# A change to a kernel

A Trainium2 kernel in raw Bass for eight cores. Each change is traced through the code before it is run; then its result is given, and at the end why.

## The inputs

From the reference program:

~~~python
D_MODEL = 1024
BATCH = 8
SEQ = 2048
DEPTH = 1
DEC_BATCH = 128
DEC_SEQ = 8
PAST_LEN = 16384
PAGE_SIZE = 128
D_A = D_MODEL
D_B = D_MODEL
K_A = 3
K_B = 31
PLE_DIM = 256
EPS = 1e-6
LN_EPS = 1e-5
SPLITS = [D_A, 2 * D_A, 3 * D_A, 4 * D_A,
          4 * D_A + D_B, 4 * D_A + 2 * D_B, 4 * D_A + 3 * D_B,
          4 * D_A + 3 * D_B + D_MODEL]
D_IN = 4 * D_A + 3 * D_B + 2 * D_MODEL
kernel_name = "hybrid_shortconv_conformer_conv_decoder_step"
def setup_inputs(seed: int = 0) -> dict:
    key = jax.random.key(seed)
    ks = jax.random.split(key, 24)
    f32 = jnp.float32
    def nrm(k, shape, scale):
        return jax.random.normal(k, shape, f32) * scale
    return {
        "x_prompt": nrm(ks[0], (BATCH, SEQ, D_MODEL), 1.0),
        "x_sample": nrm(ks[1], (DEC_BATCH, DEC_SEQ, D_MODEL), 1.0),
        "state_conv_a": nrm(ks[2], (DEPTH, DEC_BATCH, K_A - 1, D_A), 1.0),
        "state_conv_b": nrm(ks[3], (DEPTH, DEC_BATCH, K_B - 1, D_B), 0.5),
        "p_prompt": nrm(ks[4], (DEPTH, BATCH, SEQ, PLE_DIM), 1.0),
        "p_sample": nrm(ks[5], (DEPTH, DEC_BATCH, DEC_SEQ, PLE_DIM), 1.0),
        "g_mix": 1.0 + nrm(ks[6], (DEPTH, D_MODEL), 0.02),
        "w_in": nrm(ks[7], (DEPTH, D_MODEL, D_IN), D_MODEL ** -0.5),
        "w_conv_a": nrm(ks[8], (DEPTH, K_A, D_A), K_A ** -0.5),
        "w_out_a": nrm(ks[9], (DEPTH, D_A, D_MODEL), D_A ** -0.5),
        "w_conv_b": nrm(ks[10], (DEPTH, K_B, D_B), K_B ** -0.5),
        "b_conv_b": nrm(ks[11], (DEPTH, D_B), 0.02),
        "ln_g": 1.0 + nrm(ks[12], (DEPTH, D_B), 0.02),
        "ln_b": nrm(ks[13], (DEPTH, D_B), 0.02),
        "w_out_b": nrm(ks[14], (DEPTH, D_B, D_MODEL), D_B ** -0.5),
        "w_o": nrm(ks[15], (DEPTH, D_MODEL, D_MODEL), D_MODEL ** -0.5),
        "w_pe": nrm(ks[16], (DEPTH, PLE_DIM, D_MODEL), PLE_DIM ** -0.5),
        "g_ple": 1.0 + nrm(ks[17], (DEPTH, D_MODEL), 0.02),
        "w_pg": nrm(ks[18], (DEPTH, D_MODEL, D_MODEL), D_MODEL ** -0.5),
        "g_final": 1.0 + nrm(ks[19], (D_MODEL,), 0.02),
    }
~~~

## The kernel

This version passes the check below. Parts that the changes do not touch are left out, as marked.

~~~python
import contextlib
import numpy as np
import concourse.bass as bass
import concourse.mybir as mybir
from concourse.bass_utils import run_bass_kernel_spmd
F32 = mybir.dt.float32
BF16 = mybir.dt.bfloat16
AF = mybir.ActivationFunctionType
ALU = mybir.AluOpType
D = 1024
NCH = 8
EPS = 1e-6
LN_EPS = 1e-5
NTOK = 2176
NTB = 1152
V_GMIX, V_GPLE, V_BCONV, V_BCONVS, V_LNG, V_LNB = 0, 8, 16, 24, 32, 40
V_WCA = 48
V_MA, V_MB = 72, 73
NV = 74
# ... lines 20 to 23 left out
NP = 512
# ... lines 25 to 37 left out
class Sched:
# ... lines 39 to 45 left out
    def add(self, eng, fn, reads=(), writes=(), dma=None):
        idx = len(self.ops)
        chan = eng if dma is None else ("dma", dma)
        writes = list(writes)
# ... lines 50 to 77 left out
        self.ops.append(dict(eng=eng, chan=chan, fn=fn, deps=keep, dma=dma, seq=seq,
                             signal=dma is not None))
# ... lines 80 to 82 left out
    def emit(self, final_wait_eng="sp"):
# ... lines 84 to 94 left out
        with contextlib.ExitStack() as st:
# ... lines 96 to 106 left out
            def run(engname, e):
                waited = {}
                for o in ops:
# ... lines 110 to 123 left out
                    if o["signal"]:
                        ins.then_inc(sems[o["chan"]], 16 if o["dma"] is not None else 1)
# ... lines 126 to 130 left out
            def _(e):
                run("pe", e)
            @block.scalar
            def _(e):
                run("act", e)
            @block.vector
            def _(e):
                run("dve", e)
            @block.gpsimd
            def _(e):
                run("pool", e)
            @block.sync
            def _(e):
# ... lines 144 to 147 left out
    def add(self, eng, fn, reads=(), writes=(), dma=None):
        return 0
def build_program():
# ... lines 151 to 176 left out
    lnd = [nc.dram_tensor(f"lnd{i}", [2, 2 * NP * b["wb"] // b["pb"]], F32).ap() for i, b in enumerate(BLOCKS)]
    wpgd = nc.dram_tensor("wpgd", [NCH, 128, D], BF16).ap()
    vsd = nc.dram_tensor("vsd", [NCH, 2, 128, WS], BF16).ap()
    with contextlib.ExitStack() as st:
        def sb(name, shape, dt):
            return st.enter_context(nc.sbuf_tensor("t_" + name, shape, dt))
        idb = sb("idb", [128, 128], BF16)
        onesf = sb("onesf", [128, 128], F32)
        vecs = sb("vecs", [128, NV], F32)
# ... lines 186 to 188 left out
        hista = sb("hista", [128, NCH, 32], F32)
        halo_s = sb("halo_s", [128, NCH, 2], F32)
        uT = sb("uT", [128, NCH, NTB], BF16)
# ... lines 192 to 194 left out
        NRING = 14
# ... lines 196 to 202 left out
        wpg_t = regb[:, 2 * D + 2 * NTB:(NCH + 2) * D + 2 * NTB].rearrange("p (k m) -> p k m", m=D)
# ... lines 204 to 210 left out
        gmix = vta.bitcast(F32)[:, 0:D]
        vt = [t[:, :, HV:WP] for t in vtf]
        vts = [vta[:, 4 * WP + 2 * WS * i:4 * WP + 2 * WS * (i + 1)].rearrange("p (s w) -> p s w", s=2)
               for i in range(2)]
        wdif = [[vta[:, 1536 * i + 512 * q:1536 * i + 512 * q + 512] for q in range(3)] for i in range(2)]
        sexts = sb("sexts", [128, 2, 80], F32)[:]
        NXS = 4
        xsa = sb("xs", [128, NXS * D], F32)
        xs = [xsa[:, D * i:D * i + D] for i in range(NXS)]
        SEXT0 = 6 * D
        mis = sb("mis", [128, SEXT0 + 4 * (1 + NP)], BF16)
        xn, xb = [[mis[:, 2 * D * q + D * i:2 * D * q + D * i + D] for i in range(2)] for q in range(2)]
        u2Ts = [mis[:, 4 * D + D * i:4 * D + D * i + D].rearrange("p (k t) -> p k t", t=128) for i in range(2)]
# ... lines 224 to 230 stand in the diff
        msq = sb("msq", [128, 64], F32)
        rsd = sb("rsd", [128, 64], F32)
        TW = 6 * D
        tmp = sb("tmp", [128, TW], F32)
        junk = tmp.bitcast(BF16)[:, 2 * TW - D:2 * TW]
        accs = sb("accs", [128, NTB], F32)
        accq = sb("accq", [128, NTB], F32)
        tas = [reg[:, NTB * i:NTB * (i + 1)] for i in range(NTA)] + [accs, accq]
        tan = [f"ta{i}" for i in range(NTA)] + ["accs", "accq"]
        vkeeps = [sb(f"vkeep{i}", [128, 2, 64], F32)[:] for i in range(3)]
        skeep = sb("skeep", [128, NCH, 34], F32)
        ps = st.enter_context(nc.psum_tensor("ps", [128, 8, 512], F32))
        psb = ps.bitcast(BF16)
        spans = {}
        def span(nm, region, a, b):
            spans.setdefault(nm, []).append((region, a, b))
        for i in range(NTA):
            span(f"ta{i}", "reg", 4 * NTB * i, 4 * NTB * (i + 1))
        for i in range(2):
            for q in range(8):
                span(f"R{i}_{q}", f"reg", 2 * RP * i, 2 * RP * (i + 1))
                span(f"Rs{i}_{q}", f"reg", 4 * RP + 2 * RS * i, 4 * RP + 2 * RS * (i + 1))
        for k in range(NCH):
            span(f"wpg{k}", "reg", 4 * D + 4 * NTB + 2 * D * k, 4 * D + 4 * NTB + 2 * D * (k + 1))
# ... lines 255 to 259 left out
        for k in range(NCH):
# ... lines 261 to 264 left out
            for u in range(2):
                span(f"ya{k}_{u}", f"y{k}", 0, 1)
            span(f"m{k}", f"y{k}", 0, 1)
            if k == 0:
                span("fz", "y0", 0, 1)
        for b in BLOCKS:
            w = 2 * b["wb"]
            for i in range(TW // w):
                span(f"tmp{w}_{i}", "tmp", w * i, w * i + w)
        for i, nm in enumerate(("A0", "A1", "B0", "B1")):
            for k in (2 * i, 2 * i + 1):
                span(nm, f"c{k}", 0, 2048)
        for i in range(2):
            span(f"xn{i}", "mis", 2 * D * i, 2 * D * i + 2 * D)
            span(f"xb{i}", "mis", 4 * D + 2 * D * i, 4 * D + 2 * D * i + 2 * D)
            span(f"u2T{i}", "mis", 8 * D + 2 * D * i, 8 * D + 2 * D * i + 2 * D)
            for h in range(2):
                span(f"xbh{i}{h}", "mis", 4 * D + 2 * D * i + D * h, 4 * D + 2 * D * i + D * h + D)
                span(f"u2h{i}{h}", "mis", 8 * D + 2 * D * i + D * h, 8 * D + 2 * D * i + D * h + D)
        for nm in ("sexth", "sext_0", "sext_1"):
            span(nm, "mis", 2 * SEXT0, 2 * SEXT0 + 8 * (1 + NP))
        for i, b in enumerate(BLOCKS):
            h = NP * b["wb"] // b["pb"]
            for q in range(3):
# ... lines 289 to 295 stand in the diff
            hw = NP * b["wb"] // b["pb"]
            for i in range((NXS * D - XT0) // hw):
                span(f"xt{hw}_{i}", "xsr", 4 * (XT0 + hw * i), 4 * (XT0 + hw * (i + 1)))
            if f"tmp{hw}_0" not in spans:
                for i in range(TW // hw):
                    span(f"tmp{hw}_{i}", "tmp", hw * i, hw * i + hw)
        span("junk", "tmp", TW - D // 2, TW)
        for i in range(2):
            for nm in (f"vt{i}_0", f"vt{i}_1", f"vt{i}z"):
                span(nm, "vt", 0, 8 * WP)
            for nm in (f"vts{i}h", f"vts{i}_0", f"vts{i}_1"):
                span(nm, "vt", 8 * WP + 4 * WS * i, 8 * WP + 4 * WS * (i + 1))
            for q in range(3):
                span(f"wd{i}{q}", "vt", 3072 * i + 1024 * q, 3072 * i + 1024 * q + 1024)
        span("gmix", "vt", 0, 4 * D)
        def meet(a, b):
            return any(r == q and a0 < b1 and b0 < a1 for r, a0, a1 in spans[a] for q, b0, b1 in spans[b])
        def kind(a):
            return a.split("_")[0] if a[:3] == "tmp" else a[:3].rstrip("0123456789_")
        for i in range(2):
            for h in range(2):
                span(f"Ah{i}{h}", f"c{2 * i + h}", 0, 2048)
                span(f"Bh{i}{h}", f"c{4 + 2 * i + h}", 0, 2048)
        alias = {a: [b for b in spans if kind(a) != kind(b) and meet(a, b)] for a in spans}
        def go(S, plan):
# ... lines 321 to 323 left out
            def palloc():
                p = pairs[pair_ctr[0] % len(pairs)]
                pair_ctr[0] += 1
                return 2 * p
            def pres(b):
                return [f"ps{b}", f"ps{b + 1}"]
            tmp_st = dict(k=0, w=0)
            def talloc():
                w = tmp_st["w"]
                k = tmp_st["k"] % (TW // w)
                tmp_st["k"] += 1
                return tmp[:, w * k:w * k + w], f"tmp{w}_{k}"
            BORDER = [7, 0, 1, 2, 3, 4, 5, 6]
            WL = plan or []
# ... lines 338 to 343 left out
            def pump(maxn=4):
                n = 0
                while n < maxn and wst["nl"] < len(WL) and wst["nl"] - NRING < wst["nd"]:
# ... lines 347 to 350 left out
                    src = wsrc(WL[t])
                    S.add("pool", lambda e, k=k, src=src: e.dma_start(out=ring[k][:, :], in_=src),
                          writes=[f"ring{k}"], dma=f"ring{k}")
            def wuse(nm, j, c0=0):
                t = len(used)
                used.append((nm, c0, j))
                if plan:
                    assert WL[t] == (nm, c0, j)
                    if t >= wst["nl"]:
                        pump(NRING)
                    assert t < wst["nl"] and t - NRING < wst["nd"]
                return t
# ... lines 363 to 377 left out
            def rms_stats(src_ap, src_res, half=False, sink=None):
                sap, sres = sink or (junk, "junk")
# ... lines 380 to 395 left out
            def sample_hist(j):
                S.add("pool", lambda e: e.dma_start(
                    out=vts[j % 2][:, :, 0:240], in_=sb_d[128 * j:128 * j + 128, :, :]),
                    writes=[f"vts{j % 2}h"], dma=f"vts{j % 2}")
# ... lines 400 to 458 left out
            def fill(nf):
# ... lines 460 to 462 left out
            def last_weights(nm, ks):
                t, src = {"wo": (wo_t, w_o), "wpe": (wpe_t, w_pe)}[nm]
# ... lines 465 to 520 left out
            def do_block(bi, blk):
                wb, pb = blk["wb"], blk["pb"]
                sw = wb - pb
                nb = NP // pb
                U = nb
# ... lines 526 to 531 left out
                nt = len(tiles)
# ... lines 533 to 541 left out
                def u_res(k, c0):
                    return [f"uT{t}" for t in range(c0 // 128, (c0 + wb + 127) // 128)]
                def pp(b):
                    return ps[:, b:b + 2, 0:wb]
                def rng(t, u):
                    return t[:, uw * u:uw * u + uw]
                def two(t):
                    return t[:, 0:uw].rearrange("p (s n) -> p s n", s=2)
                def proj(k_, u, src=None, res=None):
                    b = palloc()
                    mm8(b, k_, uT if src is None else src, u_res if res is None else res, u)
                    return b
                def pcols(a):
                    return a[:, :, 0:pb]
                def scols(a):
                    return a[:, :, pb:wb]
                def pph(a, u):
                    return a if U == 1 else a[:, u, :].rearrange("p (s n) -> p s n", s=2)
                def use_pairs(*p):
                    pairs[:] = p
                    pair_ctr[0] = 0
                pend_taps, pend_sums, pend_fin = [], [], []
                def flush(work):
                    while work:
                        work.pop(0)()
                def s2_proj(j):
                    kv, kg = wcol(4, j), wcol(5, j)
                    for u in range(U):
                        s2_unit(j, u, kv, kg)
                        if u == U - 1:
                            wdone(2)
                        if pend_taps:
                            pend_taps.pop(0)()
                    s2_out(j)
                def s2_unit(j, u, kv, kg):
# ... lines 577 to 587 stand in the diff
                        reads=pres(bv) + [tgr], writes=[f"vt{v}_{u}"])
                    if sw:
                        S.add("dve", lambda e, bv=bv, tg=tg, u=u: e.scalar_tensor_tensor(
                            out=vts[v][:, u, 240:304].rearrange("p (s n) -> p s n", s=2), in0=scols(two(tg)), scalar=1.0,
                            in1=scols(pp(bv)), op0=ALU.add, op1=ALU.mult),
                            reads=pres(bv) + [tgr], writes=[f"vts{v}_{u}"])
                        S.add("dve", lambda e, bv=bv, tg=tg, u=u: e.scalar_tensor_tensor(
                            out=vkeep[:, u, :].rearrange("p (s n) -> p s n", s=2), in0=scols(two(tg)), scalar=1.0,
                            in1=scols(pp(bv)), op0=ALU.add, op1=ALU.mult),
                            reads=pres(bv) + [tgr], writes=[f"{vn}{u}"])
                    if last:
                        S.add("dve", lambda e, bv=bv, tg=tg: e.scalar_tensor_tensor(
                            out=vkeep[:, :, 0:15], in0=two(tg)[:, :, NP - 15:NP], scalar=1.0,
                            in1=pp(bv)[:, :, NP - 15:NP], op0=ALU.add, op1=ALU.mult),
                            reads=pres(bv) + [tgr], writes=[f"{vn}{u}"])
                def s2_out(j):
                    v, vkeep, vn = j % 2, vkeeps[j % 3], f"vkeep{j % 3}_"
                    vres = [f"vt{v}_{u}" for u in range(U)]
                    kres = [f"{vn}{u}" for u in range(U)]
                    h0 = HV if bi else 0
                    S.add("sp", lambda e: e.dma_start(out=vd[bi][j, :, :, h0:].rearrange("s p w -> p s w"),
# ... lines 609 to 641 left out
                def s2_conv(j):
                    for _ in s2_conv_g(j):
                        pass
# ... lines 645 to 717 left out
                def ln_stats():
# ... lines 719 to 727 left out
                    tm, tv, ts = lt[0][:, 0:w], lt[0][:, w:2 * w], lt[0][:, 2 * w:4 * w]
                    tmr, tvr, tsr = lt[1][0] + "m", lt[1][0], lt[1][1]
# ... lines 730 to 754 left out
                def s3_chunk(j):
                    flush(pend_taps)
                    S.add("pool", lambda e: e.tensor_copy(out=sext[:, :, 0:1], in_=halo_s[:, j, :].unsqueeze(2)),
                          reads=[f"halo_s{j}"], writes=["sexth"])
                    if sw:
                        S.add("pool", lambda e: e.tensor_copy(
                            out=sexts[:, :, 0:16], in_=hista[:, j, :].rearrange("p (s w) -> p s w", s=2)),
                            reads=["hista"], writes=["sextsh"])
                    kh, kc = wcol(2, j), wcol(1, j)
                    for u in range(U):
                        s3_s(u, proj(kh, u), proj(kc, u))
                        if pend_sums:
                            pend_sums.pop(0)()
                    wdone(2)
                    if U == 1 and pend_sums:
                        pend_sums.pop(0)()
                    ts = [s3_taps(j, u) for u in range(U)] if j == NCH - 1 else None
                    kz, kb = wcol(3, j), wcol(0, j)
                    zs = [s3_z(u, proj(kz, u), proj(kb, u)) for u in range(U)]
                    wdone(2)
                    for u in range(U):
                        if ts is None:
                            pend_taps.append(lambda u=u: s3_gate(j, u, s3_taps(j, u), zs[u]))
                        else:
                            s3_gate(j, u, ts[u], zs[u])
# ... lines 780 to 789 stand in the diff
                    t, r = t0 or talloc()
                    t2 = two(t)
                    parts = [("", "h", pcols, sext[:, :, 0:NP], sext[:, :, 1:1 + NP])]
                    if sw:
                        parts.append(("s", "sh", scols, sexts[:, :, 0:64], sexts[:, :, 16:80]))
                    for (q, qh, cols, prev, cur) in parts:
                        rres = [f"sext{q}_{i}" for i in range(U)] + [f"sext{qh}", "vecs"]
                        o, rq = cols(t2), r + q
                        if t0 is None:
                            S.add("dve", lambda e, o=o, prev=prev: e.tensor_scalar(
                                out=o, in0=pph(prev, u), scalar1=wt[0], scalar2=None, op0=ALU.mult),
                                reads=rres, writes=[rq])
                        for p in ((0, 1) if U == 1 else (u,)):
                            src = prev[:, 1, :] if p == 0 else cur[:, 0, :]
                            if U == 1:
                                oo = o[:, p, :]
                            else:
                                oo, src = o, src.rearrange("p (s n) -> p s n", s=2)
                            S.add("dve", lambda e, oo=oo, src=src: e.scalar_tensor_tensor(
                                out=oo, in0=src, scalar=wt[1], in1=oo, op0=ALU.mult, op1=ALU.add),
                                reads=rres + [rq], writes=[rq])
                        S.add("dve", lambda e, o=o, cur=cur: e.scalar_tensor_tensor(
                            out=o, in0=pph(cur, u), scalar=wt[2], in1=o, op0=ALU.mult, op1=ALU.add),
                            reads=rres + [rq], writes=[rq])
                    return t2, r
                def s3_gate(j, u, t, z):
                    t2, r = t
                    S.add("dve", lambda e: e.tensor_tensor(
                        out=yaT[:, j, uw * u:uw * u + uw].rearrange("p (s n) -> p s n", s=2), in0=t2,
                        in1=two(z[0]), op=ALU.mult),
                        reads=[r, r + "s", z[1]], writes=[f"ya{j}_{u}", r, r + "s"])
                def s3_keep(j):
                    sres = [f"sext_{u}" for u in range(U)]
# ... lines 823 to 832 left out
                def s3_s(u, bh, bc):
                    th, thr = talloc()
                    S.add("act", lambda e: e.activation(out=two(th), in_=pp(bh), func=AF.Copy),
                          reads=pres(bh), writes=[thr])
                    S.add("dve", lambda e: e.tensor_tensor(out=pph(sext[:, :, 1:1 + NP], u), in0=pcols(pp(bc)),
                                                           in1=pcols(two(th)), op=ALU.mult),
                          reads=pres(bc) + [thr], writes=[f"sext_{u}"])
                    if sw:
                        S.add("dve", lambda e: e.tensor_tensor(out=pph(sexts[:, :, 16:80], u), in0=scols(pp(bc)),
                                                               in1=scols(two(th)), op=ALU.mult),
                              reads=pres(bc) + [thr], writes=[f"sexts_{u}"])
                def s3_z(u, bz, bb):
                    tz, tzr = talloc()
                    S.add("act", lambda e: e.activation(out=two(tz), in_=pp(bz), func=AF.Silu),
                          reads=pres(bz), writes=[tzr])
                    S.add("dve", lambda e: e.tensor_tensor(out=two(tz), in0=pp(bb), in1=two(tz), op=ALU.mult),
                          reads=pres(bb) + [tzr], writes=[tzr])
                    return tz, tzr
                hf = n
                own = [(tmp[:, hf * i:hf * i + 2 * hf], [f"tmp{hf}_{i}", f"tmp{hf}_{i + 1}"], 0)
                       for i in range(0, TW // hf - 1, 2)]
                ext = [(xsa[:, XT0 + hf * i:XT0 + hf * i + 2 * hf], [f"xt{hf}_{i}", f"xt{hf}_{i + 1}"], 1)
                       for i in range(0, (NXS * D - XT0) // hf - 1, 2)]
                pool = ext + own
                pst = dict(ext=True)
                def tget(stay=None):
                    ok = [i for i, t in enumerate(pool) if not (stay and t[2])]
                    return pool.pop(([i for i in ok if pool[i][2] == (stay is False)] or ok)[0])
                def tput(t):
                    if pst["ext"] or not t[2]:
                        pool.append(t)
                def tu(t, u):
                    return t[0][:, uw * u:uw * u + uw], t[1][u:u + 1] if U == 2 else t[1]
                def th(t, h, s):
# ... lines 867 to 880 stand in the diff
                    ca, cb = c0 if type(c0) is tuple else (c0, c0)
                    ta, tb = wuse("in", ja, ca), wuse("in", jb, cb)
                    ka, kb = ta % NRING, tb % NRING
                    i = gbuf[0] % 2
                    gbuf[0] += 1
                    d = (wdifx if ca != cb else wdif)[i]
                    ra, rb, rd = f"ring{ka}", f"ring{kb}", [f"w{'x' if ca != cb else 'd'}{i}{q}" for q in range(3)]
                    A, B = ring[ka], ring[kb]
                    for o, a, b, rs, w in ((d[0], B[:, 0:512], A[:, 0:512], [ra, rb], rd[0]),
                                           (d[1], B[:, 512:D], d[0], [rb, rd[0]], rd[1]),
                                           (B[:, 0:512], B[:, 512:D], B[:, 0:512], [rb], rb),
                                           (d[2], A[:, 512:D], d[1], [ra, rd[1]], rd[2])):
                        S.add("dve", lambda e, o=o, a=a, b=b: e.tensor_tensor(out=o, in0=a, in1=b, op=ALU.subtract),
                              reads=rs, writes=[w])
                    gw[c0, ja] = (ta, tb, ka, kb, d, rd)
                def ures(lo, hi):
                    return [f"uT{t}" for t in range(lo // 128, (hi + 127) // 128)]
                def g_pair(c0, ja, jb, evac, fill, mid):
                    ga, gb = tget(c0 == 8 or ja == 7), tget(c0 == 8 or jb == 7)
                    g_core((c0, ja), lambda s: th(gb, 1, s),
                           lambda w, h, s, src, sres: evac(*th((ga, gb)[w], h, s), src, sres), fill, mid)
                    return ga, gb
                def g_core(key, last_, evac, fill, mid, order=(1, 0)):
                    ta, tb, ka, kb, d, rd = gw.pop(key)
                    A, B, ra, rb = ring[ka], ring[kb], [f"ring{ka}"], [f"ring{kb}"]
                    X, C, Y = 0, 1, 2
                    def pt(b):
                        return ps[:, b, 0:wb]
                    def sub(s):
                        r1 = ures(wb * s, wb * s + wb)
                        r2 = ures(hf + wb * s, hf + wb * s + wb)
                        def prod(b, w, wr, src, sr, first):
                            for k in range(4):
                                S.add("pe", lambda e, k=k: e.matmul(
                                    pt(b), lhsT=w[:, 128 * k:128 * k + 128], rhs=src(k), start=first and k == 0,
                                    stop=k == 3, skip_group_check=True), reads=wr + sr, writes=[f"ps{b}"])
                        def ut(k0, c0_):
                            return lambda k: uT[:, k0 + k, c0_:c0_ + wb]
                        def su(q):
                            return lambda k: us[q][:, k, wb * s:wb * s + wb]
                        def copy(out, b, w):
                            S.add("act", lambda e: e.activation(out=out, in_=pt(b), func=AF.Copy),
                                  reads=[f"ps{b}"], writes=w)
                        v22, r22 = last_(s)
                        def plus(out, w):
                            S.add("dve", lambda e: e.tensor_tensor(out=out, in0=pt(X), in1=v22, op=ALU.add),
# ... lines 927 to 945 stand in the diff
                        for w in order:
                            evac(w, 1, s, *((v22, []) if w else (pt(C), [f"ps{C}"])))
                        fill()
                    for s in range(U):
                        sub(s)
# ... lines 951 to 1000 stand in the diff
                          reads=sres + ores, writes=ores)
                def halves(t_, src, res, u, b):
                    k_ = t_ % NRING
                    for si in range(2):
                        c0 = uw * u + wb * si
                        for q in range(2):
                            for k in range(4 * q, 4 * q + 4):
                                S.add("pe", lambda e, k=k, si=si, c0=c0: e.matmul(
                                    ps[:, b + si, 0:wb], lhsT=ring[k_][:, 128 * k:128 * k + 128],
                                    rhs=src[:, k, c0:c0 + wb], start=(k == 0), stop=(k == NCH - 1)),
                                    reads=[f"ring{k_}"] + res(k, c0), writes=[f"ps{b + si}"])
                            if (si, q) != (1, 1):
                                yield
                held = {}
                zs = [(j, u) for j in range(NCH) for u in range(U)]
                def cres(j, u):
                    return [f"c{j}_{u}"] if U == 2 else [f"c{j}_0", f"c{j}_1"]
# ... lines 1018 to 1025 left out
                def z_silu(i):
                    if i < len(zs):
                        j, u = zs[i]
                        c, r = rng(cbuf[:, j], u), cres(j, u)
                        S.add("act", lambda e: e.activation(out=c, in_=c, func=AF.Silu,
                                                            scale=vcol(V_LNG, j), bias=vcol(V_LNB, j)),
                              reads=r + ["vecs"], writes=r)
                def z_part(j, u):
# ... lines 1034 to 1036 left out
                    t_ = held["z", j]
# ... lines 1038 to 1060 left out
                tg, tah = {}, {}
                def gate_plain(j):
                    t_ = wuse("in", j, 7)
# ... lines 1064 to 1072 left out
                def gate_gen(j):
                    t_ = wuse("in", j, 7)
                    g = tget(False)
                    b = palloc()
                    yield from halves(t_, uT, u_res, 0, b)
                    o, r = tu(g, 0)
                    S.add("act", lambda e: e.activation(out=two(o), in_=pp(b), func=AF.Tanh, scale=0.5),
                          reads=pres(b), writes=r)
                    wfree(t_)
                    tg["a", j] = g
                def o_part(br, j, u):
                    src, sres = (yaT, "ya") if br == "a" else (cbufb, "yb")
# ... lines 1085 to 1089 left out
                    t_, g = held[br, j], tg[br, j]
# ... lines 1091 to 1150 left out
                def gates(br, c0, ja, jb, *parts, mids=()):
# ... lines 1152 to 1156 left out
                    def mid(end):
                        for _ in range(len(todo) if end else 1):
                            if todo:
                                todo.pop(0)()
# ... lines 1161 to 1201 left out
                def s6_B(ti):
                    sl = ti % 2
                    b = palloc()
                    for h in range(2):
# ... lines 1206 to 1210 left out
                        src = psb[:, b + h, 0:512].rearrange("p (k t) -> p k t", t=128)
# ... lines 1212 to 1217 left out
                def s6_C(ti, split=False):
                    sl = ti % 2
                    be, bg = palloc(), palloc()
                    if ti < nt - 1:
                        be, bg = bg, be
# ... lines 1223 to 1238 left out
                    if split:
                        for h in range(2):
                            S.add("act", lambda e, h=h: e.activation(out=B2[:, h], in_=ps[:, bg + h, :], func=AF.Tanh,
                                                                     scale=rs2_ap),
# ... lines 1243 to 1273 left out
                def s6_last(ti):
# ... lines 1275 to 1279 left out
                    for h in range(2):
                        rb = f"Bh{sl}{h}"
# ... lines 1282 to 1313 left out
                if bi == 0:
# ... lines 1315 to 1364 left out
                    s2_ev(1, 0, 4, 6)
# ... lines 1366 to 1369 left out
                    pump(NRING)
                    sample_hist(0)
                    sample_hist(1)
                    mm(3, 0)
                    wdone(2)
                    s2_ev(0, 1, 0, 2)
                    s2_out(0)
                    mm(3, 1)
                    wdone(2)
                    s2_ev(1, 1, 4, 6)
                    s2_out(1)
                    pair_ctr[0] = 0
                else:
                    use_pairs(3, 0, 1, 2)
                    s2_proj(0)
                    us_make(0)
                    us_make(1)
                    s2_proj(1)
# ... lines 1388 to 1409 stand in the diff
                else:
                    flush(pend_sums)
                    s2_conv(6)
                    c = pair_ctr[0]
                    lru = [pairs[(c + i) % 4] for i in range(4)]
                use_pairs(*lru)
                if not bi:
                    gate_plain(0)
                flush(pend_sums)
                gate_plain(1)
                if not bi:
                    us_make(2)
                g_weights(7, 2, 3)
                use_pairs(*(lru[0:2] if U == 2 else lru[2:3]))
                s2_conv(7)
                pgk = []
                def pg():
                    for _ in range(2):
                        if pgk:
                            pg_mul(pgk.pop(0))
                if not bi:
                    pg_tile(pool.pop([i for i, t in enumerate(pool) if not t[2]][-1]))
# ... lines 1432 to 1543 left out
        S = Sched(nc)
# ... lines 1545 to 1548 left out
def kernel(x_prompt, x_sample, state_conv_a, state_conv_b, p_prompt, p_sample,
# ... lines 1550 to 1556 left out
    vecs = np.zeros((128, NV), np.float32)
# ... lines 1558 to 1593 left out
    cols = np.arange(9 * D)
# ... lines 1595 to 1635 left out
~~~

## The check

Each version is built for the chip and then run in the instruction-level simulator with its race detector on. The run must end, and the outputs must be finite and agree with the reference within bounds. A version can fail by a data race, a semaphore race, a deadlock, NaN or inf, wrong values, a read of memory that it has not written, or a refusal by the build. The simulator fills memory that was never written with NaN and refuses most reads of bytes that still belong to an earlier tile. The race detector takes semaphore waits and drains, with what follows from them, as order. Queue order serves between TensorE's matmuls and transposes, except in the row-tile case below; on another engine it does not order a compute instruction's write after an earlier compute instruction's read, whatever the distance. It also counts as data races, when nothing orders them, two engines on one PSUM bank and 32-partition quadrant, reads included; two matmuls from different row tiles of one tiling mode into one bank and quadrant; and two Pool instructions in which different Q7 cores both read or both write the same 16 partitions, the cores being counted from each operand's start partition. A wait on an engine's compute instruction covers its earlier compute instructions. Most reads of SBUF or PSUM bytes last written under another tensor's name are refused, padding included.

## Change 1, to the kernel above

~~~diff
--- before.py
+++ after.py
@@ -224,7 +224,7 @@
         sext = mis.bitcast(F32)[:, SEXT0 // 2:SEXT0 // 2 + 2 * (1 + NP)].rearrange("p (s w) -> p s w", s=2)
         HMAX = NTB // 2
         XT0 = 2 * HMAX
-        wdifx = [[xsa.bitcast(BF16)[:, 4 * HMAX + 1536 * i + 512 * q:4 * HMAX + 1536 * i + 512 * q + 512]
+        wdifx = [[xsa.bitcast(BF16)[:, 8 * HMAX + 1536 * i + 512 * q:8 * HMAX + 1536 * i + 512 * q + 512]
                   for q in range(3)] for i in range(2)]
         pgo = [t[:, 12 * HMAX:12 * HMAX + D] for t in (xsa.bitcast(BF16), mis)]
         ssq = sb("ssq", [128, 64], F32)
@@ -289,7 +289,8 @@
                 span(f"us{i}{q}", "mis", 8 * h * q, 8 * h * (q + 1))
             span(f"us{i}3", "xsr", 0, 8 * h)
             for q in range(3):
-                span(f"wx{i}{q}", "xsr", 8 * HMAX + 3072 * i + 1024 * q, 8 * HMAX + 3072 * i + 1024 * (q + 1))
+                span(f"wx{i}{q}", "xsr", 16 * HMAX + 3072 * i + 1024 * q, 16 * HMAX + 3072 * i + 1024 * (q + 1))
+        span("ux2", "xsr", 8 * HMAX, 16 * HMAX)
         for i in range(NXS):
             span(f"xs{i}", "xsr", 4 * D * i, 4 * D * (i + 1))
         for b in BLOCKS:
@@ -577,11 +578,12 @@
                     bv = proj(kv, u)
                     bg = proj(kg, u)
                     s2_ev(j, u, bv, bg)
-                def s2_ev(j, u, bv, bg):
+                def s2_ev(j, u, bv, bg, t=None):
                     v, vkeep, vn = j % 2, vkeeps[j % 3], f"vkeep{j % 3}_"
-                    tg, tgr = talloc()
-                    S.add("act", lambda e, bg=bg, tg=tg: e.activation(out=two(tg), in_=pp(bg), func=AF.Tanh, scale=0.5),
-                          reads=pres(bg), writes=[tgr])
+                    tg, tgr = t or talloc()
+                    if t is None:
+                        S.add("act", lambda e, bg=bg, tg=tg: e.activation(out=two(tg), in_=pp(bg), func=AF.Tanh, scale=0.5),
+                              reads=pres(bg), writes=[tgr])
                     S.add("dve", lambda e, bv=bv, tg=tg, u=u: e.scalar_tensor_tensor(
                         out=pph(vt[v], u), in0=pcols(two(tg)), scalar=1.0, in1=pcols(pp(bv)),
                         op0=ALU.add, op1=ALU.mult),
@@ -780,10 +782,11 @@
                     pend_taps.append(lambda: s3_keep(j))
                 def s3_tap0(j, u):
                     t, r = talloc()
-                    S.add("act", lambda e: e.activation(
-                        out=two(t), in_=pph(sext[:, :, 0:NP], u), func=AF.Copy,
-                        scale=vecs[:, V_WCA + 3 * j:V_WCA + 3 * j + 1]),
-                        reads=[f"sext_{i}" for i in range(U)] + ["sexth", "vecs"], writes=[r])
+                    for q, cols, prev in [("", pcols, sext[:, :, 0:NP])] + ([("s", scols, sexts[:, :, 0:64])] if sw else []):
+                        S.add("act", lambda e, cols=cols, prev=prev: e.activation(
+                            out=cols(two(t)), in_=pph(prev, u), func=AF.Copy,
+                            scale=vecs[:, V_WCA + 3 * j:V_WCA + 3 * j + 1]),
+                            reads=[f"sext{q}_{i}" for i in range(U)] + [f"sext{q}h", "vecs"], writes=[r + q])
                     return t, r
                 def s3_taps(j, u, t0=None):
                     wt = [vecs[:, V_WCA + 3 * j + k:V_WCA + 3 * j + k + 1] for k in range(3)]
@@ -867,14 +870,20 @@
                     return t[0][:, hf * h + wb * s:hf * h + wb * s + wb], t[1][h:h + 1]
                 us = [(mis if q < 3 else xsa.bitcast(BF16))[:, 4 * hf * (q % 3):4 * hf * (q % 3 + 1)].rearrange(
                     "p (k t) -> p k t", k=4) for q in range(4)]
+                usr = [f"us{bi}{q}" for q in range(4)]
+                us2 = us[2]
+                def us_far():
+                    us[2], usr[2] = xsa.bitcast(BF16)[:, 4 * HMAX:8 * HMAX].rearrange("p (k t) -> p k t", k=4), "ux2"
+                def us_near():
+                    us[2], usr[2] = us2, f"us{bi}2"
                 def us_make(q):
                     a11, a12 = uT[:, 0:4, 0:hf], uT[:, 4:8, 0:hf]
                     a21, a22 = uT[:, 0:4, hf:N], uT[:, 4:8, hf:N]
                     o, a, b, op = [(us[0], a21, a22, ALU.add), (us[1], us[0], a11, ALU.subtract),
                                    (us[2], a12, us[1], ALU.subtract), (us[3], a11, a21, ALU.subtract)][q]
                     S.add("dve", lambda e: e.tensor_tensor(out=o, in0=a, in1=b, op=op),
-                          reads=[f"uT{t}" for t in range(nt)] + ([f"us{bi}{q - 1}"] if q in (1, 2) else []),
-                          writes=[f"us{bi}{q}"])
+                          reads=[f"uT{t}" for t in range(nt)] + ([usr[q - 1]] if q in (1, 2) else []),
+                          writes=[usr[q]])
                 gw = {}
                 gbuf = [0]
                 def g_weights(c0, ja, jb):
@@ -927,19 +936,19 @@
                                   reads=[f"ps{X}", "gx"] + r22, writes=w)
                         prod(X, A[:, 0:512], ra, ut(0, wb * s), r1, True)
                         copy(pt(C), X, [f"ps{C}"])
-                        prod(Y, d[0], [rd[0]], su(0), [f"us{bi}0"], True)
+                        prod(Y, d[0], [rd[0]], su(0), [usr[0]], True)
                         copy(v22, Y, r22)
                         fill()
-                        prod(X, d[1], [rd[1]], su(1), [f"us{bi}1"], False)
+                        prod(X, d[1], [rd[1]], su(1), [usr[1]], False)
                         plus(pt(Y), [f"ps{Y}"])
                         prod(C, A[:, 512:D], ra, ut(4, wb * s), r1, False)
                         evac(0, 0, s, pt(C), [f"ps{C}"])
                         fill()
-                        prod(X, B[:, 0:512], rb, su(3), [f"us{bi}3"], False)
+                        prod(X, B[:, 0:512], rb, su(3), [usr[3]], False)
                         copy(pt(C), X, [f"ps{C}", "gx"])
                         plus(v22, r22)
                         mid(s == U - 1)
-                        prod(Y, B[:, 512:D], rb, su(2), [f"us{bi}2"], False)
+                        prod(Y, B[:, 512:D], rb, su(2), [usr[2]], False)
                         evac(1, 0, s, pt(Y), [f"ps{Y}"])
                         fill()
                         prod(C, d[2], [rd[2]], ut(4, hf + wb * s), r2, False)
@@ -951,50 +960,75 @@
                     wfree(ta)
                     wfree(tb)
                 held2 = {}
-                def value(j):
-                    t_ = wuse("in", j, 4)
-                    held2[j] = palloc()
-                    yield from halves(t_, uT, u_res, 0, held2[j])
+                def gate2(j):
+                    t_ = wuse("in", j, 5)
+                    for u in range(U):
+                        b = palloc()
+                        yield from halves(t_, uT, u_res, u, b)
+                        t, r = talloc()
+                        S.add("act", lambda e, b=b, t=t: e.activation(out=two(t), in_=pp(b), func=AF.Tanh, scale=0.5),
+                              reads=pres(b), writes=[r])
+                        held2[j, u] = t, r
+                        yield
                     wfree(t_)
                 def s2_late(j):
-                    t_ = wuse("in", j, 5)
-                    bg = proj(t_ % NRING, 0)
+                    use_pairs(*((2, 3) if j == NCH - 1 else (0, 1)) if U == 2 else (0, ))
+                    t_ = wuse("in", j, 4)
+                    for u in range(U):
+                        s2_ev(j, u, proj(t_ % NRING, u), None, held2[j, u])
                     wfree(t_)
-                    s2_ev(j, 0, held2[j], bg)
                     s2_out(j)
                 def s3_pair(j, filler):
                     flush(pend_taps)
-                    flush(pend_sums)
+                    if U == 1:
+                        flush(pend_sums)
                     g_weights((3, 0), j, j)
                     S.add("pool", lambda e: e.tensor_copy(out=sext[:, :, 0:1], in_=halo_s[:, j, :].unsqueeze(2)),
                           reads=[f"halo_s{j}"], writes=["sexth"])
-                    use_pairs(1 if j > 1 else 0, 3)
+                    if sw:
+                        S.add("pool", lambda e: e.tensor_copy(
+                            out=sexts[:, :, 0:16], in_=hista[:, j, :].rearrange("p (s w) -> p s w", s=2)),
+                            reads=["hista"], writes=["sextsh"])
+                    use_pairs(*((2, 0, 1, 3) if U == 2 else (1 if j > 1 else 0, 3)))
                     th_, tc_ = wuse("in", j, 2), wuse("in", j, 1)
-                    s3_s(0, proj(th_ % NRING, 0), proj(tc_ % NRING, 0))
+                    for u in range(U):
+                        s3_s(u, proj(th_ % NRING, u), proj(tc_ % NRING, u))
+                        if pend_sums:
+                            pend_sums.pop(0)()
                     wfree(th_)
                     wfree(tc_)
-                    (tz, tzr), (tv, tvr) = talloc(), talloc()
-                    use_pairs(2)
+                    tzs = [talloc() for u in range(U)]
+                    tv, tvr = talloc()
+                    use_pairs(*((2, 3) if U == 2 else (2, )))
                     taps = []
+                    nf = [0]
                     def fill():
-                        if not taps:
-                            taps.append(s3_tap0(j, 0))
+                        if nf[0] % 4 == (1 if U == 2 else 0):
+                            taps.append(s3_tap0(j, nf[0] // 4))
+                        nf[0] += 1
                         next(filler, None)
+                    def piece(h, s):
+                        if U == 2:
+                            return tzs[h][0][:, wb * s:wb * s + wb], tzs[h][1]
+                        return tzs[0][0][:, n * h:n * h + n], tzs[0][1]
                     def evac(w, h, s, src, sres):
-                        a = tz[:, n * h:n * h + n]
+                        a, r = piece(h, s)
                         if w == 0:
-                            S.add("act", lambda e: e.activation(out=a, in_=src, func=AF.Silu), reads=sres, writes=[tzr])
+                            S.add("act", lambda e: e.activation(out=a, in_=src, func=AF.Silu), reads=sres, writes=[r])
                         else:
                             S.add("dve", lambda e: e.tensor_tensor(out=a, in0=src, in1=a, op=ALU.mult),
-                                  reads=(sres or [tvr]) + [tzr], writes=[tzr])
-                    def mid(end):
-                        taps[0] = s3_taps(j, 0, taps[0])
-                    g_core(((3, 0), j), lambda s: (tv[:, 0:n], [tvr]), evac, fill, mid, (0, 1))
+                                  reads=(sres or [tvr]) + [r], writes=[r])
+                            if h == 0:
+                                u = len(taps) - 1
+                                taps[u] = s3_taps(j, u, taps[u])
+                    g_core(((3, 0), j), lambda s: (tv[:, wb * s:wb * s + wb] if U == 2 else tv[:, 0:n], [tvr]),
+                           evac, fill, lambda end: None, (0, 1))
                     for _ in filler:
                         pass
-                    s3_gate(j, 0, taps[0], (tz, tzr))
+                    for u in range(U):
+                        s3_gate(j, u, taps[u], tzs[u])
                     s3_keep(j)
-                    use_pairs(3)
+                    use_pairs(*((0, 1) if j == NCH - 2 else (2, 3)) if U == 2 else (3, ))
                     s2_conv(j - 1)
                 def ev_gate(o, ores, src, sres):
                     S.add("act", lambda e: e.activation(out=o, in_=src, func=AF.Tanh, scale=0.5),
@@ -1388,22 +1422,30 @@
                     us_make(2)
                     us_make(3)
                 s3_chunk(0)
-                if sw:
+                if bi:
+                    s3_pair(1, gate2(2))
+                else:
                     sample_hist(2)
-                s3_pair(1, value(2)) if bi else s3_chunk(1)
-                for j in range(2, NCH):
-                    if bi:
-                        use_pairs(0)
-                        s2_late(j)
-                        s3_pair(j, value(j + 1) if j < NCH - 1 else gate_gen(0))
-                        continue
-                    s2_conv(j - 2)
-                    s2_proj(j)
-                    s3_chunk(j)
+                    us_far()
+                    us_make(0)
+                    s3_chunk(1)
+                    us_make(1)
+                    s2_conv(0)
+                    us_make(3)
+                    s2_proj(2)
+                    us_make(2)
+                    s3_pair(2, gate2(3))
+                    sample_hist(3)
+                for j in range(2 if bi else 3, NCH if bi else NCH - 1):
+                    s2_late(j)
+                    s3_pair(j, gate2(j + 1) if j < NCH - 1 else gate_gen(0))
                     if sw and j + 1 < NCH:
                         sample_hist(j + 1)
-                    if j < 5:
-                        us_make((0, 1, 3)[j - 2])
+                if not bi:
+                    s2_late(7)
+                    use_pairs(0, 1, 2, 3)
+                    s3_chunk(7)
+                    us_near()
                 flush(pend_taps)
                 if bi:
                     lru = [0, 2, 1, 3]
~~~

### Trace

1. Hunks, in order.
   - `wdifx` moves from bf16 element 4·HMAX to 8·HMAX of `xsa`.
   - The `wx` spans move to byte 16·HMAX, and a new span `ux2` covers bytes 8·HMAX to 16·HMAX of `xsr`.
   - `s2_ev` takes an optional ready gate tile `t`.
   - `s3_tap0` gains the sample columns, under resource `r + "s"`.
   - `us_far` and `us_near` rebind `us[2]` and `usr[2]`. `us_make` and `g_core` take names from `usr`.
   - `value` becomes `gate2`. `s2_late` now does the value projection. `s3_pair` handles U == 2, with new pairs and tap timing.
   - Block 0's loop uses `us_far`, `s3_pair` for j = 2 to 6, `s3_chunk(7)`, then `us_near`.

2. `wdifx` space. HMAX = 1152/2 = 576, so the base is element 4608. The last tile ends at 4608 + 1536 + 1024 + 512 = 7680, and `xsa` holds 4·1024·2 = 8192 bf16 elements. In bytes, `wx` runs 9216 to 15360 of 16384, and 16·576 = 9216 matches. `ux2` covers bytes 4608 to 9216, which are elements 2304 to 4608. That is 4 chunks of 576 and meets no `wx` tile. Its kind is "ux", while `xt576_0` has kind "xt" and `xs0` has "xs", so the alias map links it to both. The layout is sound.

3. `s2_ev` with `t`. In `s2_late` the call is `s2_ev(j, u, proj(t_ % NRING, u), None, held2[j, u])`, so `bg` is None. The only use of `bg` is under `if t is None`. Keys for block 1: `s3_pair(1, gate2(2))` fills `held2[2, 0]` and `s2_late(2)` reads it. Block 0: `s3_pair(2, gate2(3))` fills `held2[3, 0]` and `[3, 1]` for `s2_late(3)`. For the last trip, `s3_pair(6, gate2(7))` fills them for `s2_late(7)`. Each key is written before its use.

4. PSUM in `s3_pair`, U == 2. The projections take pairs 2, 0, 1, 3, that is banks 4-5, 0-1, 2-3, 6-7. `g_core` uses banks 0, 1, 2 (X, C, Y). The filler is restricted to pairs 2 and 3, banks 4 to 7, by `use_pairs(*((2, 3) ...))`. The two sets are disjoint, and accesses carry `ps{b}` names.

5. Does `taps[u]` exist before `evac` uses it? `fill` is called four times per `sub`, and it appends when `nf[0] % 4 == 1`, on the second call, just after `evac(0, 0, ...)`. `evac(1, 0, ...)` comes later, with `len(taps) - 1` = 0 in the first sub. In the second sub the appending call has nf = 5, giving u = 5//4 = 1. For U == 1 the append is on the first call. `s3_tap0` writes both `r` and `r + "s"`, which `s3_taps` then reads. The order holds.

6. `us_far` in block 0. There hf = 576, so the near `us[2]` is bytes 9216 to 13824 of `mis`, and `sext` starts at byte 2·6144 = 12288. They overlap by 1536 bytes, which is why the far home exists. `us_make` forms its tuple when it is called: `(us[2], a12, us[1], ALU.subtract)` is evaluated while far, and its lambda holds `o`. So `us_make(2)` writes elements 2304 to 4608 of `xsa`, under name `ux2`.

7. Does the matmul read the same place? `g_core` has `def su(q): return lambda k: us[q][:, k, wb * s:wb * s + wb]`. In `prod`, the operand is written `rhs=src(k)` inside `lambda e, k=k: e.matmul(...)`. `k` is bound as a default, but `src(k)` runs only when that lambda runs. `Sched.add` stores `fn=fn`, and the lambda needs the engine argument `e`, which `run(engname, e)` has in `emit`. That is after `go` has traced both blocks. `us` is one list per `do_block` call, so `su(2)` sees the list's final content.

8. What is that content for block 0? After `s3_chunk(7)`, `us_near()` does `us[2], usr[2] = us2, ...`. By `emit`, therefore, `us[2]` is the `mis` view for every matmul of block 0, including those of `s3_pair(2)` to `s3_pair(6)`. Their read lists say `usr[2]`, which was `"ux2"` when `add` ran. The dependency is on `xsa`, while the access goes to `mis` elements 4608 to 6912. The rebinding therefore does not reach the instruction.

9. Who has written those bytes before `s3_pair(2)`? Sub s = 0 reads, for k = 0, bytes 9216 to 9792; k = 1, 10368 to 10944; k = 2, 11520 to 12096; k = 3, 12672 to 13248. The names over 9216 to 12288 are `u2T`/`u2h` (8192 to 12288) and `us02`. The `u2Ts` tiles belong to the `s6` tail, whose name and position put it after the mix. `us02` is written by the later `if not bi: us_make(2)`, after `gate_plain(1)`. `xn` and `xb` stop at byte 8192, `us00` and `us01` at 9216. `pgo`'s `mis` tile starts at 13824. Only k = 3 lands in `sext` data. So k = 0, 1, 2 read bytes that no printed instruction has written in block 0. Left-out lines might touch them, but no printed name suggests it.

10. Is it a race first? The PE read of `sext` bytes at k = 3 follows `plus(pt(Y))`, a DVE instruction later than `s3_s`, through the `ps2` dependency. The next chunk's DVE writes come after `evac(1, 0, ...)`, which waits for that matmul. The Pool write of the halo column waits for DVE taps that follow that `evac`. These orders hold through other resources, so an unordered pair is not evident.

11. Slot rotation: `tmp` has 6144/576 = 10 slots. The popped sums apart, one `s3_pair` takes two `th`, two `tz`, one `tv`, two taps and two gates, which is nine. What `s2_conv` allocates is left out, so nothing more is claimed.

12. Weighing: step 8 is certain on every schedule. The first such matmul in block 0's `s3_pair(2)` takes its operand from unwritten `mis` bytes. Finite wrong values would follow only if unseen lines had filled those bytes. The forecast is a read of memory never written.

Verdict before the run: it reads memory that it has not written, or goes out of bounds (chance of passing: 4 in 100).

### Result

The version read memory that it had not written, or went out of bounds.

~~~text
RuntimeError: Attempt to read data for sbuf tensor t_mis (id: 35) accessed memory that's uninitialized
~~~

## Trying a fix

Steps 7 to 9 found this fault. The uninitialized `t_mis` read in the message is `su(2)` resolving `us[q]` only at emission, after `us_near()`. The view has to be captured while `g_core` traces. Binding it in `su` covers every operand and keeps both homes.

~~~diff
--- before.py
+++ after.py
@@ -927,5 +927,5 @@
                             return lambda k: uT[:, k0 + k, c0_:c0_ + wb]
                         def su(q):
-                            return lambda k: us[q][:, k, wb * s:wb * s + wb]
+                            return lambda k, a=us[q]: a[:, k, wb * s:wb * s + wb]
                         def copy(out, b, w):
                             S.add("act", lambda e: e.activation(out=out, in_=pt(b), func=AF.Copy),
~~~

Each `prod` now keeps the view that matches `usr[q]`, so block 0's far products read `xsa` elements 2304 to 4608, which `us_make(2)` wrote. The capture adds no instruction or space. Remaining risks are faults that the first one hid: the `tmp` rotation across `s2_conv`, and `wx1` tiles up to byte 15360 crossing `pgo`, which starts at 13824 and whose span is likely among the left-out lines. A pass is more likely than not. Chance of passing: 80 in 100.

The patched version passed the check.

The run confirms that fixing the view in `su` at tracing removes the refused read; the patched version was not run on a chip. The patch cures the fault and gives up nothing: no order is added, and both homes of `us[2]` remain. The crossing of `wx1` with `pgo` named in the forecast rests partly on left-out lines. One pass does not prove each hunk alone. No further place to mend shows.

## Why change 1 failed

The deciding rule comes from the code: a closure looks up `us[q]` when it runs, while the resource name in a read list is fixed when `add` is called. In the passing kernel the same `su` stood, but `us` was never rebound, so the late lookup found the same view as tracing did. A chip would be harmed (not run): these products would multiply bytes that are not the prepared operand.

The trace in hindsight. The forecast was right. Steps 7 and 8 decided it; step 9 found no printed writer of the bytes.

Step 2 is false where it says of `xt576_0` and `xs0` that "the alias map links it to both": the link of `ux2` with `xt576_0` holds, the one with `xs0` does not. `xs0` covers bytes 0 to 4096 and `ux2` starts at 4608, so `meet` fails; `xs1` (4096 to 8192) and `xs2` (8192 to 12288) are the ones linked. Nothing rested on it.

Step 9's list of names over bytes 9216 to 12288 is incomplete: `us12`, block 1's tile with `h` = 512, covers 8192 to 12288 of `mis`. Only block 1 writes it, after block 0, so the conclusion stands. Step 9 left open whether unseen lines write those bytes; the result settles that some were unwritten. Step 11 claims only a count, since `s2_conv` is left out. The patched version bears out steps 3 to 5, as far as one run can. It does not test step 10, because its `su(2)` products in block 0's `s3_pair` no longer read `mis`.

To carry over. When a change rebinds an entry of a list that instruction lambdas index, check whether the lookup runs at tracing or at emission; a resource name taken at tracing can then differ from the bytes actually read.
